# A change to a kernel

A Trainium2 kernel in raw Bass. Each change is traced through the code before it is run; then its result is given, and at the end why.

## The inputs

From the reference program:

~~~python
D_MODEL = 1024
BATCH = 1
SEQ = 256
DEPTH = 1
HEAD_DIM = 64
MIX_WIDTH = D_MODEL
FOX_WIDTH = MIX_WIDTH // 2
SB_WIDTH = MIX_WIDTH - FOX_WIDTH
N_FOX_HEADS = FOX_WIDTH // HEAD_DIM
N_SB_HEADS = SB_WIDTH // HEAD_DIM
IN_PROJ_WIDTH = 3 * FOX_WIDTH + 3 * SB_WIDTH + N_FOX_HEADS
Q_BLOCK = 128
N_MEM = 256
N_XATTN_HEADS = 4
XATTN_HEAD_DIM = D_MODEL // N_XATTN_HEADS
N_GROUPS = 4
EXPERTS_PER_GROUP = 4
N_EXPERTS = N_GROUPS * EXPERTS_PER_GROUP
TOP_K_IN_GROUP = 2
D_FF_EXPERT = D_MODEL // 4
EPS = 1e-6
DEPTH_2 = 2
GRID_W = 64
CTX_LEN = 256
F_GROUPS = 4
F_GROUP_DIM = D_MODEL // 16
F_WIDTH = F_GROUPS * F_GROUP_DIM
M_HEADS = 4
M_HEAD_DIM = 3 * D_MODEL // 32
M_WIDTH = M_HEADS * M_HEAD_DIM
M_CHUNK = 64
K_CONV = 5
A_HEADS = 4
A_NOPE = 64
A_ROPE = 32
A_V = 3 * D_MODEL // 32
A_WIDTH = A_HEADS * A_V
Q_LORA = D_MODEL // 4
KV_LORA = D_MODEL // 8
ROPE_THETA = 10000.0
MLP_HIDDEN = 4 * D_MODEL
MIX_WIDTH_2 = F_WIDTH + M_WIDTH + A_WIDTH
_drawn_inputs = setup_inputs
def setup_inputs(seed=0):
    out = dict(first_inputs(seed))
    for name, value in second_inputs(seed + 1).items():
        if name != "x":
            out[name + "_2"] = value
    return out
def setup_inputs(seed=0):
    import zlib
    import numpy as np
    out = dict(_drawn_inputs(seed))
    spreads = {}
    factors = {'norm_fox_out': 2.827,
     'norm_sb_out': 2.868,
     'norm_xattn': 8.0,
     'norm_mem': 8.0,
     'norm_ffn': 3.016,
     'b_router_group': 64.0,
     'b_router_expert': 6.702,
     'norm_final': 2.692,
     'g_norm1_2': 8.0,
     'g_norm2_2': 4.611,
     'g_mlstm_2': 27.814,
     'g_q_norm_2': 8.0,
     'g_kv_norm_2': 8.0}
    for name, (base, spread) in spreads.items():
        noise = np.random.default_rng([zlib.crc32(name.encode()), seed]).standard_normal(out[name].shape)
        drawn = base * np.exp(spread * noise) if base else spread * noise
        out[name] = __import__('jax').numpy.asarray(drawn.astype(out[name].dtype))
    for name, factor in factors.items():
        out[name] = (out[name] * factor).astype(out[name].dtype)
    return out
~~~

## The kernel

This version passes the check below. Parts that the changes do not touch are left out, as marked.

~~~python
from contextlib import ExitStack
import numpy as np
import concourse.bass as bass
from concourse import mybir
F32 = mybir.dt.float32
F32R = mybir.dt.float32r
ALU = mybir.AluOpType
ACT = mybir.ActivationFunctionType
AX_X = mybir.AxisListType.X
P = 128
D = 1024
KT = D // P
# ... lines 13 to 19 left out
MH = 4
MD = 96
RD = 32
# ... lines 23 to 33 left out
LAYER_PIECES = 1 + N_IN2 + N_OUT2 + N_UPDN
# ... lines 35 to 43 left out
S_L = S_MOE + N_MOE
# ... lines 45 to 51 left out
for _l in range(NL):
# ... lines 53 to 65 left out
for _l in range(NL):
# ... lines 67 to 71 left out
LOOPED = ("n1_1", "fin2")
# ... lines 73 to 80 left out
for _l in range(NL):
# ... lines 82 to 100 left out
OUT_NORMS = [_name for _name, _, _ in NORM_LIST if _name not in V_N and _name not in ("fin1", "ctx")]
def value_count(name, step):
    return V_AT[name] + (_HEAD_STEPS.index(step) if name.startswith("y_") else step) + 1
def normed(name):
    if name == "xattn":
        return JOBS.emptied(JOBS.number("xq", 3))
# ... lines 107 to 133 left out
for _i, (_kind, _n) in enumerate(SEQ + [(None, 0)]):
# ... lines 135 to 166 left out
MOD_LATE = MOD_OUT2 + 6
# ... lines 168 to 174 left out
UNITS = [("fox", h, None) for h in range(NF)] + [("xat", h, None) for h in range(NX)]
for _l in range(NL):
    if _l == 0:
        UNITS += [(f"mctx{_l}", h, None) for h in range(MH)]
    UNITS += [(f"mlat{_l}", h, q) for h in range(MH) for q in range(TB)]
UNIT0 = {}
for _i, _u in enumerate(UNITS):
    UNIT0.setdefault(_u[0], _i)
class Jobs:
    def __init__(self):
        self.first, self.engines, self.counted = {}, [], []
    def add(self, phase, count, engine, counted=True):
        self.first[phase] = len(self.engines)
        self.engines += [engine] * count
        self.counted += [counted] * count
    def number(self, phase, j=0):
        return self.first[phase] + j
    def full(self, n):
# ... lines 193 to 198 stand in the diff
JOBS = Jobs()
for _phase, _count, _engine in [("qk", 8, "act"), ("v", 4, "act"), ("xkv", 8, "act"), ("out1", 4, "dve"),
                                ("xq", 4, "dve"), ("xo", 4, "dve")]:
    JOBS.add(_phase, _count, _engine)
# ... lines 203 to 215 stand in the diff
        def S(name):
            if name not in sems:
                sems[name] = stack.enter_context(nc.semaphore(name))
            return sems[name]
        base = (nc.sbuf_base + 31) // 32 * 32
        top = [0]
        def at(name, shape, off, dtype=F32):
            n = int(np.prod(shape[1:]))
            return nc.alloc_sbuf_tensor_at(name, list(shape), dtype, offset=base + 4 * off)
# ... lines 225 to 232 left out
        uh = at("uh", [P, KT, 2 * T], uh_at, F32R)
# ... lines 234 to 258 left out
        w0 = take(16464)
# ... lines 260 to 281 left out
        hidh = at("hidh", [P, 2, T], w0 + 4608, F32R)
        hidl = at("hidl", [P, 2, T], w0 + 5120, F32R)
        pick = at("pick", [P, TB, 3 * P], w0 + 5632, F32R)
        place = at("place", [P, 3, T], w0 + 6400, F32R)
        count_up = at("count_up", [P, 3 * P], w0 + 7168)
# ... lines 287 to 293 stand in the diff
        hq = at("hq", [P, 4, MD], w0 + 3072)
        hy = at("hy", [P, 4, MD], w0 + 3456)
        qc = at("qc", [P, 6, 512], w0 + 4160)
        qc3 = at("qc3", [MD, 2, 512], w0 + 7232)
        mv = at("mv", [P, 4, MH, MD + 1], w0 + 8256)
        mo = at("mo", [P, 3, 512], w0 + 9808)
# ... lines 300 to 305 left out
        cq = at("cq", [P, 2, 512], w0 + 14416)
        ckv = at("ckv", [P, 512], w0 + 15440)
        kr = at("kr", [MD, 512], w0 + 15952)
# ... lines 309 to 320 left out
        rows = [rows_buf[32 * d:32 * d + MH] for d in range(2)]
        pair = [stack.enter_context(nc.psum_tensor(f"pair{i}", [P, 1024], F32)) for i in range(4)]
        bank = [pair[i // 2][:, 512 * (i % 2):512 * (i % 2) + 512] for i in range(8)]
# ... lines 324 to 341 left out
        def tab(name, rows=P):
            a, n = COL[name]
            return table[0:rows, a:a + n]
# ... lines 345 to 347 left out
        ident, ones = tab("ident"), tab("ones")
        row_ident = [ident[32 * d:32 * d + MH, 32 * d:32 * d + MH] for d in range(2)]
        m_ge = tab("m_ge").rearrange("p (k t) -> p k t", k=2)
        rt_bank = bank[JOBS.number("moe_y", 3) % 4]
        gate_banks = [bank[6], bank[JOBS.number("moe_y", 2) % 4]]
        turn_banks = [bank[JOBS.number("moe_y", j) % 4] for j in range(3)] + [bank[6], bank[7], bank[5], bank[4]]
# ... lines 354 to 356 left out
        slots = route[:, 64:82].rearrange("p (g c) -> p g c", g=3)
# ... lines 358 to 374 left out
        def sm_parts(i):
            kind, _, q = UNITS[i]
# ... lines 377 to 395 left out
        def full(eng, phase, j=0):
            n = JOBS.number(phase, j)
            eng.wait_ge(S("job_full"), JOBS.full(n))
            return bank[n % 4]
        def emptied(ins, engine):
            ins.then_inc(S(f"job_emptied_{engine}"), 1)
        def wait_emptied(eng, phase, j):
            sem, count = JOBS.emptied(JOBS.number(phase, j))
            eng.wait_ge(S(sem), count)
# ... lines 405 to 439 left out
        def _(sp):
# ... lines 441 to 461 left out
            for t, (g, j) in enumerate(MOE_ORDER):
# ... lines 463 to 481 left out
        def _(pool):
# ... lines 483 to 505 left out
            pool.wait_ge(S("job_full"), JOBS.full(JOBS.number("v", 3)))
# ... lines 507 to 509 left out
            pool.wait_ge(S("job_full"), JOBS.full(JOBS.number("xkv", 7)))
# ... lines 511 to 514 left out
            load_w(in_w[1], MOD_IN + 1, MOD_IN)
            sem, count = JOBS.emptied(JOBS.number("moe_y", 3))
            pool.wait_ge(S(sem), count)
            load_c([in_c[:, k, :] for k in range(2)])
            pool.wait_ge(S("conv_sum"), 2)
# ... lines 520 to 525 stand in the diff
                if l == 0 and h == 3:
                    pool.wait_ge(S("ml_e"), 8)
                cols = lin_cols(l)
                pool.dma_start(rb(l, h, k, cols), ml_dram[l, :, h, cols].rearrange("(o d) t -> o d t", o=1)
# ... lines 530 to 535 stand in the diff
                pool.wait_ge(S("rows_out"), 32 * (l + 1))
                pool.wait_ge(S("gcol_full"), 2 * l + 2)
                for k in range(2):
                    row_load(l, 2, k)
                pool.wait_ge(S("job_full"), JOBS.full(JOBS.number(f"va_{l}", 3)))
# ... lines 541 to 547 left out
                sem, count = JOBS.emptied(JOBS.number(f"mo_{l}", 2))
                pool.wait_ge(S(sem), count)
                for t in range(3):
                    to = slice(RD * t, RD * (t + 1))
                    pool.tensor_copy(qc3[to, 0, :], qc[MD:P, t, :]).then_inc(S("qc_moved"), 1)
                    pool.tensor_copy(qc3[to, 1, cols], qc[MD:P, 3 + t, cols]).then_inc(S("qc_moved"), 1)
                    pool.tensor_copy(mo3[to, cols], mo[MD:P, t, cols]).then_inc(S("mo_moved"), 1)
# ... lines 555 to 559 left out
                for j in range(2):
                    pool.wait_ge(S("u_l"), U_AT[f"y_{l}"] + MH + j + 1)
                    for q in range(4):
                        for dst, src in ((uh, yfh), (ul, yfl)):
                            pool.tensor_copy(dst[MD:P, 4 * j + q, cols],
                                             src[32 * q:32 * q + 32, j, cols]).then_inc(S("y_moved"), 1)
                if l + 1 < NL:
                    pool.wait_ge(S("job_full"), JOBS.full(JOBS.number(f"out_{l}", 0)))
# ... lines 568 to 573 left out
        def _(act):
# ... lines 575 to 577 left out
            def hi_part(s, in_count, used):
                act.wait_ge(S(f"piece_in{s}"), in_count)
                act.wait_ge(S("piece_used"), used)
                act.activation(wh[:, s, :], ring[:, s, :], ACT.Copy).then_inc(S("w_hi"), 1)
            def split(to):
                while hi_at[0] <= min(to, hi_end[0] - 1):
# ... lines 584 to 588 left out
                    act.activation(part_of(wh, n), staged(n), ACT.Copy).then_inc(S("w_hi"), 1)
# ... lines 590 to 614 left out
            def round_u(name, i, parts, ready=None):
                sem, count = ready or ("u_v", value_count(name, i))
                act.wait_ge(S(sem), count)
                for hi, v, bias in parts:
                    if bias is None:
                        last = act.activation(hi, v, ACT.Copy)
# ... lines 621 to 623 left out
            def round_tiles(name, cols, steps=8):
                for k in range(steps):
                    j = k + (4 if name == "sb" else 0)
                    round_u(name, k, [(uh[:, j, cols], uv[:, j, cols], None)])
# ... lines 628 to 638 left out
            def transposed(i):
# ... lines 640 to 643 left out
                act.activation(probT[i % 2][:, 0:n], bank[6][:, 0:n], ACT.Copy).then_inc(S("sm_pt"), 1)
# ... lines 645 to 740 left out
            for c in range(8):
                act.wait_ge(S("turned_full"), c + 1)
                act.activation(tok_chunk(uh if c < 4 else ul, c % 4), turn_banks[c][:, :].rearrange("p (a t) -> p a t", a=2),
                               ACT.Copy).then_inc(S("turned"), 1)
# ... lines 745 to 758 left out
            def gathered(f):
                act.wait_ge(S("xg_full"), f + 1)
                act.activation(xgh[:, f, :], bank[6 + f % 2][:, 0:3 * P], ACT.Copy).then_inc(S("xg_hi"), 1)
            def crowd_out(g):
                act.wait_ge(S("crowd_y"), g)
                act.activation(xgh[:, :, crowd(g)], pair[3][:, :].rearrange("p (f t) -> p f t", f=KT),
                               ACT.Copy).then_inc(S("crowd_y_hi"), 1)
            for i, (kind, n) in enumerate(SEQ):
                x, last = eg[:, i % 2, :], FRONT[i][-1]
                if kind == "unit":
# ... lines 769 to 771 left out
                    if i == 0:
                        act.wait_ge(S("gate_full"), 1)
                        for j in range(2):
                            act.activation(gates[:, 2 * j:2 * j + 2, :], gate_banks[j][:, :].rearrange("p (a t) -> p a t", a=2),
                                           ACT.Copy).then_inc(S("gate_set"), 1)
# ... lines 777 to 782 left out
                    act.activation(hidh[:, i % 2, :], x, ACT.Copy).then_inc(S("moe_hi"), 1)
# ... lines 784 to 791 left out
                act.activation(x, bank[4 + i % 2][:, 0:T], ACT.Silu, scale=slots[:, g - 1, 4:5]).then_inc(S("crowd_silu"), 1)
# ... lines 793 to 797 left out
                act.activation(hidh[:, i % 2, :], bank[4 + i % 2][:, 0:T], ACT.Copy).then_inc(S("crowd_hi"), 1)
# ... lines 799 to 801 left out
            def round_ctx(k):
                round_u("c1_0", k, [(uh[:, k, CTX], uv[:, k, CTX], modv[:, 2 * k + 1:2 * k + 2])])
# ... lines 804 to 824 left out
            def round_mod(l, k2):
                first = l * 48 + (0 if k2 == 0 else 24)
                name = f"n{k2 + 1}_{l}"
                for k in range(KT):
                    parts = []
                    for which, cols in ((0, LAT), (1, CTX)):
# ... lines 831 to 833 left out
                        parts.append((uh[:, k, cols], uv[:, k, cols], modv[:, c:c + 1]))
                    round_u(name, k, parts)
            for l in range(NL):
                cols = lin_cols(l)
                n = cols.stop - cols.start
                p0 = S_L + l * LAYER_PIECES + 1
# ... lines 840 to 842 left out
                for j in range(6):
                    split(p0 + j + AHEAD)
                    if l == 0 and j == 1:
                        for t in range(4):
                            square("fin1", t, res[:, 2 * t:2 * t + 2, LAT], P, 512)
                    if l == 0 and j == 5:
# ... lines 849 to 854 stand in the diff
                    else:
                        last = act.activation(qkp[:, j, :, 2:258], b[:, :].rearrange("p (s t) -> p s t", s=2), ACT.Copy)
                    emptied(last, "act")
# ... lines 858 to 872 stand in the diff
                    act.activation(qc[:, j, cc], qc[:, j, cc], ACT.Silu).then_inc(S("conv_done"), 1)
                act.preload_act_table_set("natural_log_exp_and_others")
                for j in range(2):
                    split(p0 + 13 + j + AHEAD)
                    b = full(act, f"cq_{l}", j)
                    emptied(act.activation(cq[:, j, cols], b[:, 0:n], ACT.Copy), "act")
                split(p0 + 15 + AHEAD)
                b = full(act, f"ckv_{l}", 0)
                emptied(act.activation(ckv[:, :], b[:, :], ACT.Copy), "act")
                wait_emptied(act, f"ckv_{l}", 0)
                if l == 0:
                    for j in range(2):
                        square("cq_0", j, cq[:, j, :], P, 512)
                else:
                    square("cq_1", 0, cq[:, :, LAT], P, 512)
                for j in range(2):
                    split(p0 + 16 + j + AHEAD)
                    b = full(act, f"pf_{l}", j)
                    if l == 0 and j == 0:
                        act.wait_ge(S("mod_used"), MOD_OUT2)
                    emptied(act.activation(pf[:, j, cols], b[:, 0:n], ACT.Copy), "act")
                for d in range(2):
# ... lines 895 to 897 left out
                    act.activation(gcol[:, d, :, :], bank[4 + d][:, 0:16].rearrange("p (a b) -> p a b", a=4),
                                   ACT.Copy).then_inc(S("gcol_in"), 1)
                def spectrum(s, phase):
                    sc = slice(cols.start + s * T, cols.start + (s + 1) * T)
                    for ft in range(2):
                        b = full(act, f"{phase}{s}_{l}", ft)
                        if phase == "fa":
                            last = act.activation(fa[:, ft, :, :], b[:, :].rearrange("p (a t) -> p a t", a=2), ACT.Copy)
                        else:
                            last = act.activation(yf[:, ft, sc], b[:, 0:T], ACT.Copy)
                        emptied(last, "act")
# ... lines 909 to 918 left out
                for h in range(MH):
                    b = full(act, f"uq_{l}", h)
                    emptied(act.activation(qa[:, h, cols], b[0:MD, 0:n], ACT.Copy, scale=MD ** -0.5), "act")
                for h in range(MH):
                    b = full(act, f"kn_{l}", h)
                    emptied(act.activation(ka[0:64, h, :], b[0:64, :], ACT.Copy), "act")
                for j in range(4):
                    b = full(act, f"va_{l}", j)
                    emptied(act.activation(va[:, j, :], b[:, 0:384], ACT.Copy), "act")
# ... lines 928 to 933 left out
                def round_y(i):
                    if i < MH:
                        round_u(f"y_{l}", i, [(uh[0:MD, i, cols], ya[:, i, cols], None)],
                                ("sm_out", UNIT0[f"mlat{l}"] + TB * (i + 1)))
                    else:
                        j = i - MH
                        round_u(f"y_{l}", i, [(yfh[:, j, cols], yf[:, j, cols], None)],
                                JOBS.emptied(JOBS.number(f"fy1_{l}" if l == 0 else f"fy0_{l}", j)))
                def head_round(h):
                    round_u(f"y_{l}", MH + 2 + h, [(uh[0:MD, MH + h, cols], gate_of(h)[:, cols], None)])
# ... lines 944 to 952 left out
                def head_scale(h):
                    if h:
                        act.wait_ge(S("ml_turned"), l * MH + h)
                    for q in qts:
                        last = act.activation(hy[:, q, :], hq[:, q, :], ACT.Copy, scale=hroot[:, q:q + 1])
                    last.then_inc(S("ml_y"), 1)
                def exps(h, kb):
                    t = 4 * (l * MH + h) + kb
                    for d in range(2):
                        if kb >= 2 or l == 0:
                            act.wait_ge(S("ml_arg"), ml_args(l, h, kb, d))
                        else:
                            act.wait_ge(S(f"rb_in{h}_{kb}"), 16 * (l + 1))
# ... lines 966 to 1044 left out
        def _(pe):
# ... lines 1046 to 1052 left out
            def claim(phase, j=0):
                n = JOBS.number(phase, j)
                if n >= 4:
                    sem, count = JOBS.emptied(n - 4)
                    pe.wait_ge(S(sem), count)
                return bank[n % 4]
# ... lines 1059 to 1070 left out
            def prod_t(o, n, c0, w, xh, xl, start, stop, **flags):
                h, lo = (x[:, n % RING, c0:c0 + w] for x in (wh, wl))
                mm(o, xh, h, start=start, stop=False, **flags)
                mm(o, xh, lo, start=False, stop=False, **flags)
                return mm(o, xl, h, start=False, stop=stop, **flags)
            def finish(ins):
                ins.then_inc(S("job_full"), 1)
# ... lines 1078 to 1080 left out
            def norm(name, p, n):
# ... lines 1082 to 1090 left out
                slots = [3] if name in LOOPED or steps == 1 else [3, (steps - 1) % 2]
# ... lines 1092 to 1416 left out
            def crowd_down(i):
# ... lines 1418 to 1422 left out
                for m in range(2):
                    parts(BACK[i][m])
                    x = slice(m * P, (m + 1) * P)
                    for c in range(2):
                        last = prod_t(bank[6 + c], BACK[i][m], c * 512, 512, hidh[:, i % 2, x], hidl[:, i % 2, x],
# ... lines 1428 to 1466 left out
            for l in range(NL):
                cols = lin_cols(l)
                n = cols.stop - cols.start
                p0 = S_L + l * LAYER_PIECES + 1
                if l:
                    norm(f"n1_{l}", P, 2 * T)
                def tiles_of(phase, j, p, width, cc):
                    b = claim(phase, j)
                    w = cc.stop - cc.start
                    parts(p)
                    for k in range(KT):
                        last = prod(b[0:width, 0:w], p, k, uh[:, k, cc], ul[:, k, cc], k == 0, k == KT - 1, m=width)
                    finish(last)
                if l == 0:
                    outs = [(lambda: bank[4], P, "ml_g_full"), (lambda: claim("mqk_0", 0), P, "job_full"),
                            (lambda: claim("mqk_0", 1), P, "job_full")]
                    parts(p0 - 1)
                    pe.wait_ge(S("w_lo"), p0 + 2)
                    def half(ready, cc, j, k):
                        o, m, _ = outs[j]
                        pe.wait_ge(S("u_l"), U_AT[ready] + k + 1)
                        return prod(o[:, cc], p0 - 1 + j, k, uh[:, k, cc], ul[:, k, cc], k == 0, k == KT - 1, m=m,
# ... lines 1489 to 1498 left out
                    for k in range(KT):
                        for j in range(3):
                            if k == KT - 1 and j:
                                begun.append(p0 - 1 + j)
# ... lines 1503 to 1505 left out
                else:
                    b = [claim(f"mqk_{l}", j) for j in range(2)]
                    together(f"n1_{l}", p0 - 1, [(bank[4][:, :], P, ALL, True, "ml_g_full"),
                                                 (b[0][:, :], P, ALL, True, "job_full"),
                                                 (b[1][:, :], P, ALL, True, "job_full")])
                for j in range(2, 6):
                    if l == 0 and j == 4:
                        norm("fin1", P, T)
                    tiles_of(f"mqk_{l}", j, p0 + j, P, ALL if j < 3 else cols)
                banks = [claim(f"mv_{l}", j) for j in range(4)]
                for s in range(4):
                    parts(p0 + 6 + s)
# ... lines 1518 to 1539 stand in the diff
                        for k, r in enumerate((0, 4)):
                            last = mm(bank[4 + d][:, 16 * k + kb * MH:16 * k + (kb + 1) * MH],
                                      rows[d][:, r, kb * P:(kb + 1) * P], row_ident[d], start=True, stop=True)
                    last.then_inc(S("gcol_full"), 1)
                cn = tab("cn").rearrange("p (b n) -> p b n", b=2)
                sn = tab("sn").rearrange("p (b n) -> p b n", b=2)
                def spectrum(s, phase):
                    c0 = cols.start + s * T
                    for ft in range(2):
                        b = claim(f"{phase}{s}_{l}", ft)
                        wait_emptied(pe, f"pf_{l}" if phase == "fa" else f"fa{s}_{l}", ft)
# ... lines 1551 to 1557 left out
                        finish(last)
# ... lines 1559 to 1574 left out
                for h in range(MH):
                    b = claim(f"uq_{l}", h)
                    for k in range(2):
                        last = mm(b[0:MD, 0:n], uq[:, k, h * MD:(h + 1) * MD], cq[:, k, cols],
                                  start=(k == 0), stop=(k == 1))
                    finish(last)
                for h in range(MH + 1):
                    b = claim(f"rot_{l}", h)
# ... lines 1583 to 1588 stand in the diff
                for h in range(MH):
                    b = claim(f"kn_{l}", h)
                    finish(mm(b[0:64, :], ukv[:, h * 64:(h + 1) * 64], ckv[:, :], start=True, stop=True))
                for j in range(4):
                    b = claim(f"va_{l}", j)
                    finish(mm(b[:, 0:384], ckv[:, j * P:(j + 1) * P], ukv[:, 256:640], start=True, stop=True))
# ... lines 1595 to 1617 left out
                def values(h, kb):
                    kk = 4 * (l * MH + h) + kb
                    pe.wait_ge(S("ml_p"), kk + 1)
                    for d in range(2):
                        b = bank[mlb(l, 2 * (h % 2) + d)]
                        for q in ml_tiles(l, kb, d):
                            opens = kb == 0 and q == ml_tiles(l, 0, d)[0]
                            last = mm(b[:, q * (MD + 1):(q + 1) * (MD + 1)], sq[:, 2 * (kb % 2) + d, q * P:(q + 1) * P],
                                      mv[:, kb, h, :], start=opens, stop=(kb == 3),
                                      skip_group_check=True)
                    last.then_inc(S("ml_v"), 1)
                def head_turn(h):
# ... lines 1630 to 1632 left out
                    for q in range(cols.start // P, 4):
                        last = pe.transpose(bank[6 + h % 2][0:MD, q * P:(q + 1) * P], hy[:, q, :], ident)
                    last.then_inc(S("ml_turned"), 1)
                for j in range(4):
                    claim(f"mlstm_{l}", j)
                keys(0, 0)
                for t, (h, kb) in enumerate(ML_STEPS):
# ... lines 1640 to 1645 left out
                    values(h, kb)
                s = p0 + N_IN2
                def output(b, m, k):
                    if m < 2:
                        pe.wait_ge(S("u_l"), U_AT[f"y_{l}"] + (k + 1 if k < MH else k + 3))
                    return prod(b[:, 0:n], s + m, k, uh[:, k, cols], ul[:, k, cols], k == 0, k == KT - 1)
                pe.wait_ge(S("ml_sum"), l * MH + MH - 1)
                pe.wait_ge(S("y_moved"), 16 * (l + 1))
                early = [bank[JOBS.number(f"out_{l}", m) % 4] for m in range(2)]
# ... lines 1655 to 1662 left out
                for m in range(2):
                    if m:
                        begun.append(s + m)
                    finish(output(early[m], m, KT - 1))
                for m in range(2, KT):
                    b = claim(f"out_{l}", m)
# ... lines 1669 to 1671 left out
                    finish(last)
                norm(f"n2_{l}", P, n)
                for half, name in enumerate("ab"):
                    pu = p0 + N_IN2 + N_OUT2 + half * 32
                    b0 = JOBS.number(f"up{name}_{l}")
                    e_dve, e_act = JOBS.emptied(b0 - 1)[1], JOBS.emptied(b0)[1]
                    if half == 0:
                        together(f"n2_{l}", pu, [(claim(f"upa_{l}", j)[:, 0:n], P, cols, True, "job_full")
                                                 for j in range(3)])
                        b = claim(f"upa_{l}", 3)
                        parts(pu + 3)
                        for k in range(KT):
                            last = prod(b[:, 0:n], pu + 3, k, uh[:, k, cols], ul[:, k, cols], k == 0, k == KT - 1)
# ... lines 1685 to 1713 left out
        def _(dve):
            ch = Chain(dve, "dve_step")
            tt, ts, stt = dve.tensor_tensor, dve.tensor_scalar, dve.scalar_tensor_tensor
# ... lines 1717 to 1845 left out
            ts(crow[:, 0, :], bank[6][0:NF, 0:T], tab("b_forget", NF), None, ALU.add).then_inc(S("fox_f"), 1)
# ... lines 1847 to 1858 left out
            dve.tensor_copy(ident_r[:, :], ident).then_inc(S("fox_c"), 1)
# ... lines 1860 to 1909 left out
            def add_to_res(phase, name, first, mods, gain, hi, lo, v):
                for s in range(4):
# ... lines 1912 to 1917 left out
                    dve.wait_ge(S("job_emptied_dve"), JOBS.emptied(JOBS.number(phase, s))[1])
                    for k in (2 * s, 2 * s + 1):
                        ts(v[:, k, :], res[:, k, LAT], tab(gain)[:, k:k + 1], None, ALU.mult).then_inc(S("u_v"), 1)
# ... lines 1921 to 1956 left out
            ts(hidl[:, 1, 0:P], ones, 0.0, None, ALU.mult).then_inc(S("moe_zero"), 1)
            ts(eps2, tab("eps"), EPS, None, ALU.mult).then_inc(S("eps2_set"), 1)
# ... lines 1959 to 1968 left out
            ts(logit_rows[0:20, :], logit_rows[0:20, :], tab("b_route", 20), None, ALU.add).then_inc(S("rt_rows"), 1)
# ... lines 1970 to 1991 left out
            ts(nbest, best, -1.0, None, ALU.mult).then_inc(S("rt_max"), 1)
# ... lines 1993 to 2060 left out
            for i, (kind, n) in enumerate(SEQ):
                x, last, b = eg[:, i % 2, :], FRONT[i][-1], bank[4 + i % 2]
                if kind == "unit":
# ... lines 2064 to 2080 left out
                    if i == 1:
                        dve.wait_ge(S("slots_full"), 1)
                        for g in range(3):
                            ts(place[:, g, :], slot_of, route[:, 1 + g:2 + g], None, ALU.is_equal)
                        dve.tensor_copy(slots[:, :, 0:5], slot_sums.rearrange("p (g c) -> p g c", g=3)[:, :, 0:5]).then_inc(
# ... lines 2086 to 2094 left out
                stt(x, b[:, T:2 * T], slots[:, g - 1, n % EG:n % EG + 1], x, ALU.mult, ALU.mult).then_inc(S("crowd_v"), 1)
# ... lines 2096 to 2109 left out
            def ctx_rest(k):
                rest("c1_0", k, [(ul[:, k, CTX], uv[:, k, CTX], uh[:, k, CTX], modv[:, 2 * k + 1:2 * k + 2])])
# ... lines 2112 to 2118 left out
            for s in range(4):
                dve.wait_ge(S("moe_down"), s + 1)
                b = bank[JOBS.number("moe_y", s) % 4]
                r = res[:, 2 * s:2 * s + 2, LAT]
                emptied(tt(r, b[:, :].rearrange("p (a t) -> p a t", a=2), r, ALU.add), "dve")
# ... lines 2124 to 2135 left out
            def mod_bias(l, first=0, last=N_MOD, gains=range(2)):
                m = slice(2 * (N_MOD * l + first), 2 * (N_MOD * l + last))
                ch.link(tt(modv[:, m], modv[:, m], tab("b_mod")[:, m], ALU.add))
                for k2 in gains:
                    c = 2 * (l * 48 + 8 + 24 * k2)
                    ch.link(stt(gmod[:, 2 * l + k2, :], modv[:, c:c + 16], 1.0, tab(f"g{k2 + 1}_{l}"),
                                ALU.add, ALU.mult))
            def norm_mod(l, k2):
# ... lines 2144 to 2147 left out
                for k in range(KT):
                    vals, lows = [], []
                    for which, cols in ((0, LAT), (1, CTX)):
# ... lines 2151 to 2158 left out
                        lows.append((ul[:, k, cols], uv[:, k, cols], uh[:, k, cols], modv[:, c:c + 1]))
                    steps.append((vals, lows))
                norm(f"n{k2 + 1}_{l}", steps)
            for l in range(NL):
                cols = lin_cols(l)
                n = cols.stop - cols.start
                p0 = S_L + l * LAYER_PIECES + 1
                norm_mod(l, 0)
# ... lines 2167 to 2176 stand in the diff
                ch.link(dve.memset(qkp[:, :, :, 258:260], 0.0))
                def gate_rows(d):
                    rr = rows[d]
                    dve.wait_ge(S("ml_ln"), 2 * l + d + 1)
                    ch.link(stt(rr[:, 1, :], rr[:, 1, :], 0.0, rr[:, 2, :], ALU.min, ALU.subtract))
# ... lines 2182 to 2195 left out
                    ts(rr[:, 3, :], rr[:, 3, :], -1.0, None, ALU.mult).then_inc(S("ml_rows"), 1)
                taps = tab(f"conv_{l}").rearrange("p (h t) -> p h t", h=8)
                def conv(j):
# ... lines 2199 to 2202 left out
                    ch.link(ts(o, qkp[:, j, segs, 0:T], taps[:, j, 0:1], None, ALU.mult))
# ... lines 2204 to 2208 left out
                for j in range(16):
                    split(p0 + j + AHEAD)
# ... lines 2211 to 2230 left out
                split(p0 + 17 + AHEAD)
                g = tab(f"g_qn_{l}")
                dve.wait_ge(S("norm_rstd"), NORM[f"cq_{l}"] + 1)
                for j in range(2):
                    last = stt(cq[:, j, cols], cq[:, j, cols], g[:, j:j + 1], rstd[:, 0:n], ALU.mult, ALU.mult)
# ... lines 2236 to 2238 left out
                for h in range(MH + 1):
                    b = full(dve, f"rot_{l}", h)
                    o = qa[:, h, LAT] if h < MH else kr[:, LAT]
# ... lines 2242 to 2244 left out
                    emptied(tt(o, o, t1, ALU.add), "dve")
                dve.wait_ge(S("job_emptied_dve"), JOBS.emptied(JOBS.number(f"rot_{l}", MH))[1])
                for h in range(MH):
                    last = dve.tensor_copy(ka[64:96, h, :], kr[64:96, :])
# ... lines 2249 to 2257 left out
                def rest_y(i):
                    if i < MH:
                        rest(f"y_{l}", i, [(ul[0:MD, i, cols], ya[:, i, cols], uh[0:MD, i, cols], None)])
# ... lines 2261 to 2265 left out
                def args(h, kb):
# ... lines 2267 to 2269 left out
                    dve.wait_ge(S(f"rb_in{h}_{kb % 2}"), 16 * (l + 1))
# ... lines 2271 to 2357 left out
                for half, name in enumerate("ab"):
# ... lines 2359 to 2363 left out
                    def late_one(i, j):
                        if half == 0:
                            t, turn, g = j + j // 2, 6, MOD_LATE + j + j // 2
                        else:
                            t, turn, g = j, 4, g0 + j
                        dve.wait_ge(S(f"mod_in{t % 2}"), i * (8 * turn) + 16 * (g // 2 + 1))
# ... lines 2370 to 2420 left out
                    b0, f0 = JOBS.number(f"dn{name}_{l}"), JOBS.full(JOBS.number(f"dn{name}_{l}"))
# ... lines 2422 to 2459 left out
                    elif nxt:
# ... lines 2461 to 2467 left out
                        for j in range(2):
                            dve.wait_ge(S("job_full"), f0 + 6 + j)
                            emptied(gated(0, 6 + j, bank[(b0 + j) % 4], 5), "dve")
# ... lines 2471 to 2482 left out
def pack(inputs):
# ... lines 2484 to 2491 left out
    def moving(w, c0, c1, k, width):
        out = []
        for c in range(c0, c1, width):
            for g in range(KT // k):
                t = np.zeros((P, PIECE), np.float32)
                part = w[g * k * P:(g + 1) * k * P, c:c + width].reshape(k, P, width).transpose(1, 0, 2)
                t[:, 0:k * width] = part.reshape(P, k * width)
                out.append(t)
        return out
    def placed(groups):
        t = np.zeros((P, KT, P), np.float32)
        for c, w in groups:
            t[:, :, c:c + w.shape[1]] = w.reshape(KT, P, -1).transpose(1, 0, 2)
        return [t.reshape(P, PIECE)]
    w = f["w_in"][0]
    slots = fm(w, 0, 1024) + fm(w, 1536, 2560) + placed([(0, w[:, 3072:])]) + moving(w, 1024, 1536, 4, T) + moving(w, 2560, 3072, 4, T)
    slots += fm(f["w_xkv"][0], 0, 1024) + moving(f["w_xkv"][0], 1024, 2048, 4, T)
    slots += fm(f["w_out"][0], 0, 1024) + fm(f["w_xq"][0], 0, 1024) + fm(f["w_xo"][0], 0, 1024)
    slots += placed([(0, f["w_router_group"][0]), (4, f["w_router_expert"][0])])
    downs = [[f["w_exp_down"][0, e][m * P:(m + 1) * P, :] for m in range(2)] for e in range(NE)]
    for g in range(NG):
        for what, n in unit_pieces():
            e, m = EG * g + n // 2, n % 2
# ... lines 2515 to 2526 stand in the diff
        for k in range(KT):
            r0 = (640 if k < MH else 256) + MD * (k % MH)
            t[0:MD, :, k, :] = wo[r0:r0 + MD].reshape(MD, KT, P)
            t[MD:, :, k, :] = wo[32 * k:32 * k + 32].reshape(32, KT, P)
        slots += [t[:, m].reshape(P, PIECE) for m in range(KT)]
        wd = f["w_down_2"][l].reshape(2, 2, 8, P, KT, P).transpose(0, 4, 1, 3, 2, 5).reshape(2, 16, P, PIECE)
        for half in range(2):
            slots += fm(f["w_up_2"][l], half * FF // 2, (half + 1) * FF // 2) + list(wd[half])
    assert len(slots) == N_PIECES
    for e in range(NE):
        both = np.concatenate([f["w_exp_gate"][0, e], f["w_exp_up"][0, e]], 1).reshape(4, 2, P, 512)
        slots += list(both.transpose(0, 2, 1, 3).reshape(4, P, PIECE)) + downs[e]
    stream = np.stack(slots)
    assert stream.shape == (N_PIECES + N_MOE, P, PIECE), stream.shape
    table = np.zeros((P, N_COLS), np.float32)
    def put(name, a, rows=P):
        c, n = COL[name]
        table[0:rows, c:c + n] = a.reshape(rows, n)
# ... lines 2545 to 2549 left out
    put("ident", np.eye(P, dtype=np.float32))
# ... lines 2551 to 2554 left out
    put("m_ge", np.concatenate([np.full((P, 2, 1), BIG), np.where(t >= key, 0.0, BIG)], 2))
# ... lines 2556 to 2558 left out
    put("cdsd", np.concatenate([cd, sd], 1) / 128.0)
# ... lines 2560 to 2562 left out
    nf = RD // 4
    freqs = (np.float32(10000.0) ** (-np.arange(nf, dtype=np.float32) / np.float32(nf))).astype(np.float32)
    ang = np.zeros((RD, T), np.float32)
# ... lines 2566 to 2580 left out
    put("eps", np.full((P, 1), EPS))
    put("tiny", np.full((P, 1), 1e-37))
# ... lines 2583 to 2589 left out
    put("b_route", np.concatenate([f["b_router_group"][0], f["b_router_expert"][0]]), 20)
    put("c16", np.concatenate([f["c_2"].reshape(8, P), f["c_ctx_2"].reshape(8, P)], 0), 16)
# ... lines 2592 to 2595 left out
    for l in range(NL):
        for k2 in (1, 2):
            g = cols_of(f[f"g_norm{k2}_2"][l])
            put(f"g{k2}_{l}", np.stack([g, g], 2))
# ... lines 2600 to 2603 left out
        for t in range(6):
            c = (384 if t < 3 else 0) + np.concatenate([MD * (t % 3) + np.arange(MD), 3 * MD + RD * (t % 3) + np.arange(RD)])
            taps[:, t, :] = f["conv_qk_2"][l][:, c].T
        put(f"conv_{l}", taps)
        bg = np.zeros((P, 1), np.float32)
        for i, row in enumerate((0, 64, 32, 96)):
            bg[row:row + MH, 0] = f["b_gates_2"][l][4 * i:4 * i + MH]
        put(f"b_g_{l}", bg)
# ... lines 2612 to 2631 left out
~~~

## The check

Each version is built for the chip and then run in the instruction-level simulator with its race detector on. The run must end, and the outputs must be finite and agree with the reference within bounds. A version can fail by a data race, a semaphore race, a deadlock, NaN or inf, wrong values, a read of memory that it has not written, or a refusal by the build. The simulator fills memory that was never written with NaN and refuses most reads of bytes that still belong to an earlier tile.

## Change 1, to the kernel above

~~~diff
--- before.py
+++ after.py
@@ -193,6 +193,8 @@
         return self.counted[: n + 1].count(True)
     def emptied(self, n):
         engine = self.engines[n]
+        if engine == "none":
+            return self.emptied(n - 4)
         if engine.startswith("mlstm"):
             return "ml_sum", MH * (int(engine[-1]) + 1)
         return f"job_emptied_{engine}", self.engines[: n + 1].count(engine)
@@ -203,13 +205,13 @@
 JOBS.add("moe_y", 4, "dve", False)
 for _l in range(NL):
     _w = 2 if _l == 0 else 1
-    for _phase, _count, _engine in [("mqk", 6, "act"), ("mv", 4, "act"), ("mo", 3, "act"), ("krt", 1, "act"), ("cq", 2, "act"),
+    for _phase, _count, _engine in [("mqk", 6, "act"), ("mv", 4, "act"), ("mo", 3, "act"), ("turn", 1, "none"), ("cq", 2, "act"),
                                     ("ckv", 1, "act"), ("pf", 2, "act"),
                                     ("fa0", 2, "act"), ("fy0", 2, "act"), ("fa1", 2 * (_w - 1), "act"), ("fy1", 2 * (_w - 1), "act"),
                                     ("uq", 4, "act"), ("rot", 5, "dve"), ("kn", 4, "act"), ("va", 4, "act"),
                                     ("mlstm", 4, f"mlstm{_l}"),
                                     ("out", 8, "dve"), ("upa", MC, "act"), ("dna", 8, "dve"), ("upb", MC, "act"), ("dnb", 8, "dve")]:
-        JOBS.add(f"{_phase}_{_l}", _count, _engine, _phase != "mlstm")
+        JOBS.add(f"{_phase}_{_l}", _count, _engine, _phase not in ("mlstm", "turn"))
 def build(nc, w_stream, mod_stream, c_rows, ml_dram, table_in, small_in, x_in, mem_in, ctx_in, out):
     with ExitStack() as stack:
         sems = {}
@@ -287,7 +289,7 @@
         route = at("route", [P, 96], w0 + 7552)
         first_i = at("first_i", [P, 8], w0 + 7648, mybir.dt.int32)
         qkp = at("qkp", [P, 6, TB, 260], w0)
-        kr_t = at("kr_t", [P, 4, RD], w0 + 3120)
+        kr_in = at("kr_in", [P, 512], w0 + 3120)
         qa = at("qa", [MD, MH, 512], w0)
         ka = at("ka", [MD, MH, 512], w0 + 2048)
         ml = at("ml", [P, 6, 512], w0)
@@ -520,6 +522,12 @@
             load_w(in_w[0], MOD_IN, MOD_IN)
             for g in range(MOD_IN + 2, MOD_OUT2):
                 load_w(in_w[g % 2], g, MOD_IN)
+            def turned_keys(l):
+                pool.wait_ge(S("kr_out"), l + 1)
+                for q in range(4):
+                    pool.dma_start(kr[64 + 8 * q:72 + 8 * q, :],
+                                   kr_in[32 * q + 4:32 * q + 12, :]).then_inc(S("kr_moved"), 16)
+            turned_keys(0)
             pool.wait_ge(S("mod_used"), MOD_OUT2)
             pool.dma_start(lw[:, :], small_in[0]).then_inc(S("lw_in0"), 16)
             def row_load(l, h, k):
@@ -530,6 +538,8 @@
                                .to_broadcast([P, 2, cols.stop - cols.start])).then_inc(S(f"rb_in{h}_{k}"), 16)
             for l in range(NL):
                 cols = lin_cols(l)
+                if l:
+                    turned_keys(l)
                 for d in range(2):
                     pool.wait_ge(S("ml_rows"), 2 * l + d + 1)
                     pool.dma_start(ml_dram[l, d], rows[d][:, 3, :]).then_inc(S("rows_out"), 16)
@@ -849,6 +859,9 @@
                         root("fin1", P, T, D, sq[:, 2, 0:T])
                     if j in (2, 3):
                         log1p_rows(rows[j - 2][:, 1, :], rows[j - 2][:, 2, :], "ml_f", 2 * l + j - 1, "ml_ln")
+                    if j == 0:
+                        act.wait_ge(S("ml_g_full"), l + 1)
+                        act.activation(kr_in[:, :], bank[4][:, :], ACT.Copy).then_inc(S("kr_out"), 1)
                     b = full(act, f"mqk_{l}", j)
                     if j >= 3 and l:
                         last = act.activation(qkp[:, j, 1, 2:258], b[:, 0:T], ACT.Copy)
@@ -858,15 +871,12 @@
                 split(p0 + 9 + AHEAD)
                 for j in range(4):
                     b = full(act, f"mv_{l}", j)
-                    act.activation(kr_t[:, j, :], b[:, 384:384 + RD], ACT.Copy)
                     emptied(act.activation(mv[:, j, :, 0:MD], b[:, 0:384].rearrange("p (h d) -> p h d", h=MH), ACT.Copy),
                             "act")
                 for j in range(3):
                     split(p0 + 10 + j + AHEAD)
                     b = full(act, f"mo_{l}", j)
                     emptied(act.activation(mo[:, j, cols], b[:, 0:n], ACT.Sigmoid), "act")
-                b = full(act, f"krt_{l}", 0)
-                emptied(act.activation(kr[64:64 + RD, :], b[0:RD, :], ACT.Copy), "act")
                 for j in range(6):
                     cc = ALL if j < 3 else cols
                     act.wait_ge(S("conv_sum"), 6 * l + j + 1)
@@ -1518,22 +1528,18 @@
                     for tb in range(4):
                         for k in range(2):
                             t = slice(tb * P, (tb + 1) * P)
-                            last = prod_t(banks[tb][:, 0:416], p0 + 6 + s, k * 416, 416, uh[:, 2 * s + k, t],
+                            last = prod_t(banks[tb][:, 0:384], p0 + 6 + s, k * 384, 384, uh[:, 2 * s + k, t],
                                           ul[:, 2 * s + k, t], s + k == 0, s == 3 and k == 1)
                         if s == 3:
                             finish(last)
                 for j in range(3):
                     tiles_of(f"mo_{l}", j, p0 + 10 + j, P, cols)
-                b = claim(f"krt_{l}")
-                wait_emptied(pe, f"mv_{l}", 3)
-                for tb in range(4):
-                    last = pe.transpose(b[0:RD, tb * P:(tb + 1) * P], kr_t[:, tb, :], ident)
-                finish(last)
                 for j in range(2):
                     tiles_of(f"cq_{l}", j, p0 + 13 + j, P, cols)
                 tiles_of(f"ckv_{l}", 0, p0 + 15, P, ALL)
                 for j in range(2):
                     tiles_of(f"pf_{l}", j, p0 + 16 + j, P, cols)
+                pe.wait_ge(S("kr_out"), l + 1)
                 for d in range(2):
                     pe.wait_ge(S("ml_rows"), 2 * l + d + 1)
                     for kb in range(4):
@@ -1583,6 +1589,8 @@
                     if h < MH:
                         wait_emptied(pe, f"uq_{l}", h)
                     src = qa[:, h, LAT] if h < MH else kr[:, LAT]
+                    if h == MH:
+                        pe.wait_ge(S("kr_moved"), 64 * (l + 1))
                     finish(mm(b[0:MD, 0:T], tab("rot", MD), src, start=True, stop=True))
                 pe.wait_ge(S("norm_out"), normed(f"ckv_{l}")[1])
                 ukv = ltab("ukv")
@@ -2167,10 +2175,10 @@
                 split(p0 + 3)
                 bg = tab(f"b_g_{l}")
                 def gate_bias(d):
-                    dve.wait_ge(S("ml_g_full"), l + 1)
+                    dve.wait_ge(S("kr_out"), l + 1)
                     ri, rf = slice(32 * d, 32 * d + MH), slice(64 + 32 * d, 64 + 32 * d + MH)
-                    ts(rows[d][:, 0, :], bank[4][ri, :], bg[ri, :], None, ALU.add)
-                    ts(rows[d][:, 1, :], bank[4][rf, :], bg[rf, :], None, ALU.add).then_inc(S("ml_f"), 1)
+                    ts(rows[d][:, 0, :], kr_in[ri, :], bg[ri, :], None, ALU.add)
+                    ts(rows[d][:, 1, :], kr_in[rf, :], bg[rf, :], None, ALU.add).then_inc(S("ml_f"), 1)
                 dve.memset(qkp[:, :, :, 0:2], 0.0)
                 dve.memset(mv[:, :, :, MD:MD + 1], 1.0)
                 dve.memset(kr[0:64, :], 0.0)
@@ -2515,12 +2523,12 @@
             slots += [downs[e][m]] if what == "down" else fm(f[f"w_exp_{what}"][0, e], m * P, (m + 1) * P)
     for l in range(NL):
         w = f["w_in_2"][l]
-        slots += placed([(c, w[:, 1792 + 4 * i:1796 + 4 * i]) for i, c in enumerate((0, 64, 32, 96))])
+        slots += placed([(c, w[:, 1792 + 4 * i:1796 + 4 * i]) for i, c in enumerate((0, 64, 32, 96))] +
+                        [(32 * i + 4, w[:, 2192 + 8 * i:2200 + 8 * i]) for i in range(4)])
         def by_heads(c):
             return [placed([(0, w[:, c + MD * t:c + MD * (t + 1)]),
                             (MD, w[:, c + 3 * MD + RD * t:c + 3 * MD + RD * (t + 1)])])[0] for t in range(3)]
-        values = np.concatenate([w[:, 1024:1408], w[:, 2192:2224]], 1)
-        slots += by_heads(640) + by_heads(256) + moving(values, 0, 416, 2, 416) + by_heads(1408)
+        slots += by_heads(640) + by_heads(256) + moving(w, 1024, 1408, 2, 384) + by_heads(1408)
         slots += fm(w, 1808, 2064) + fm(w, 2064, 2192) + fm(w, 0, 256)
         wo = f["w_out_2"][l]
         t = np.zeros((P, KT, KT, P), np.float32)
~~~

### Trace

**Step 1. Hunks in order.**
- `Jobs.emptied`: a "none" engine delegates to `n - 4`.
- Job list: `krt` (act, counted) becomes `turn` (none, uncounted), still one slot.
- `kr_t` [P,4,32] at w0+3120 becomes `kr_in` [P,512] there.
- Pool: `turned_keys` makes four DMAs `kr_in` to `kr[64:96]`, sem `kr_moved`; called before the `mod_used` wait and at the top of layer 1.
- ACT: at j == 0, bank 4 is copied to `kr_in`, sem `kr_out`; the `kr_t` copies and the `krt` evacuation go.
- PE: value width 416 to 384, transposes removed, waits on `kr_out` and `kr_moved` added.
- DVE: `gate_bias` reads `kr_in` after `kr_out`.
- Packing: gate piece gains rope columns; value pieces narrow.

**Step 2. Job arithmetic.** Let `turn_l` be number N. Then mv_3 = N-4, mo = N-3..N-1, cq = N+1, N+2, ckv = N+3, pf_0 = N+4. Does pf_0 claim a free bank? `claim` calls `emptied(N)`, which returns `emptied(N-4)`, the ACT count through mv_3. Nothing uses that bank between, so this is the exact condition. cq_0 waits for mo_0, cq_1 for mo_1, ckv for mo_2, pf_1 for cq_0. ACT no longer increments for the slot, and "none" is absent from `count("act")`. PE no longer calls `finish` for it, and `_phase not in ("mlstm", "turn")` makes it uncounted. Keeping the slot preserves every later n % 4. Both layers agree.

**Step 3. Value pieces.** `moving(w, 1024, 1408, 2, 384)` has one c and g = 0..3: four pieces, each with 768 columns filled. PE reads `k * 384, 384`: k=0 gives 0..384, k=1 gives 384..768. For s=0 the row tiles are 0,1 and for s=3 they are 6,7, matching `uh[:, 2*s+k, t]`. Output is 384 fp32, 1536 bytes, inside a 2 KiB bank. ACT reads `b[:, 0:384]` as 4 by 96. The piece count is unchanged.

**Step 4. Gate piece.** Gates occupy columns 0..4, 64..68, 32..36, 96..100. Rope groups go to 4..12, 36..44, 68..76, 100..108: disjoint. `m` is P both in `outs` for layer 0 and in `together` for layer 1, so all 128 rows of bank 4 are written and unused rows are zero products. The DMA for q reads `kr_in[32q+4:32q+12]` into `kr[64+8q:72+8q]`: q=0 gives 64..72, q=2 gives 80..88, q=3 gives 88..96. Source columns 2192+8q keep their order. The old path gave `kr[64+i]` the same product with column 2192+i. Both token halves are covered: layer 1's `together` uses ALL. The values agree.

**Step 5. Bank 4.** Could ACT's read meet a PE write? ACT waits `ml_g_full` >= l+1. PE's printed next write of bank 4 is the gcol transfer, now after `pe.wait_ge(S("kr_out"), l + 1)`. The bank of `norm("fin1")` is in left-out lines; however, before it at j == 4 PE has claimed mqk_2 and mqk_3, while the mqk_4 claim follows. Is ACT's read ordered before that norm? The norm needs ACT's `square("fin1")` data, issued at j == 1 after the copy in ACT's strict FIFO, and `root` comes later still. That orders its matmuls behind the read. DVE no longer touches bank 4 here, so there is no ACT and DVE collision on it.

**Step 6. Footprint of `kr_in`.** It spans w0+3120..3632. `qkp` holds 6·2·260 = 3120 words and ends exactly there; `qc` starts at 4160. It overlaps `ka` (2048..4096), `hq` (3072..3456) and `hy` (3456..3840). Can `ka` be written while a DMA still reads `kr_in`? PE waits `kr_moved` before the fifth rot matmul; `kn` matmuls follow it on PE, and ACT writes `ka[0:64]` only after `full(act, kn)`. DVE copies `ka[64:96]` after rot MH, also behind that wait. `hq` and `hy` come later. DVE's own reads in `gate_bias` precede `ml_rows`, which PE awaited before. Every overwrite is closed.

**Step 7. Earlier owners of those bytes.** In layer 0 the write moves earlier and is wider than `kr_t`. MoE tensors there are read by PE and DVE. The copy follows `ml_g_full`, whose last matmul waits for the last `u_l` of n1_0, which follows the moe_y additions. So those readers are behind it. The addresses of `in_w` and `in_c` are left out, and those loads do run in this window; this cannot be settled from printed lines. In layer 1, layer 0's attention and MLP reads are behind the residual that feeds n1_1.

**Step 8. `kr`.** DVE's memset covers partitions 0..64, the DMAs 64..96: disjoint. Readers are PE's rot matmul, after `kr_moved` >= 64 or 128, and DVE after `full(dve, rot)`, thus transitively after the DMAs. Four DMAs share one semaphore, and the Trainium skill's DMA page warns that intermediate counts prove nothing; the wait is for the whole 64, and layer 1's four start only after layer 0's 64 was consumed through the chain. The memset precedes `ml_rows` on DVE, which PE waits on.

**Step 9. Pool queue deadlock?** `turned_keys(0)` waits `kr_out` 1 after all loads below MOD_OUT2 are issued. `kr_out` needs bank 4's product, hence n1_0; its modulation does not come from any later pool item. Then `lw` loads, needed by uq. Can the earlier loads stall on rot? ACT's pf_0 already waits `mod_used` MOD_OUT2, so those finish before rot. Layer 1: `kr_out` 2 precedes `ml_rows`, which pool awaits next anyway. No cycle.

**Step 10. DVE now waiting on ACT.** ACT's copy stands after `split(p0 + AHEAD)` and before mqk_0. That split may need `piece_used` from PE, and PE needs low parts. DVE ran `split(p0 + 3)` before `gate_bias`, so PE can finish the first group and start piece p0+2. The exact call site is left out, but the copy depends on no `ml_f`; ACT meets `log1p_rows` only at j == 2. No cycle is visible.

**Step 11. Operand legality.** `ts` reads SBUF `kr_in[ri]` with `bg[ri]` on the same start partition (0, 32, 64 or 96), one tensor input plus a pointer scalar, so it is not itself the two-tensor instruction of the Vector page's hazard. ACT's copy is PSUM fp32 to SBUF fp32. The DMAs keep fp32 and take partitions from dim 0. The removed `wait_emptied(pe, mv, 3)` served `kr_t`; pf_0's claim restates it.

**Step 12. Weighing.** No fault is found. The riskiest access is the enlarged `kr_in`, read by DMA under the later `ka`; it is closed by `pe.wait_ge(S("kr_moved"), 64 * (l + 1))`. The residue is the unseen placement of the modulation buffers. The forecast is a pass.

Verdict before the run: it passes the check (chance of passing: 85 in 100).

### Result

The version passed the check.

## Why change 1 passed

A near version failed with a data race:

~~~text
PsumBankConflict: PSUM bank conflict (core 0): DVE READ(pair2) and the earlier Activation READ(pair2) both use PSUM bank 4, partitions 0-31, and nothing orders them: the earlier instruction is Activation instruction #855 and engine DVE is only synchronized with Activation instructions through #851.
Prior Instruction I-3277 : ACT Activation wait:S[ml_g_full]>=2 out=[dt.float32@kr_in_105_set:[[512, 128], [1, 512]]] in=[dt.float32@pair2_set:[[1024, 128], [1, 512]], 0, 1, 0] func=ActivationFunctionType.Copy  update:S[kr_out]++1
[cut]
~~~

From that version to this one:

~~~diff
--- before.py
+++ after.py
@@ -860,4 +860,7 @@
                     if j in (2, 3):
                         log1p_rows(rows[j - 2][:, 1, :], rows[j - 2][:, 2, :], "ml_f", 2 * l + j - 1, "ml_ln")
+                    if j == 0:
+                        act.wait_ge(S("ml_g_full"), l + 1)
+                        act.activation(kr_in[:, :], bank[4][:, :], ACT.Copy).then_inc(S("kr_out"), 1)
                     b = full(act, f"mqk_{l}", j)
                     if j >= 3 and l:
@@ -866,7 +869,4 @@
                         last = act.activation(qkp[:, j, :, 2:258], b[:, :].rearrange("p (s t) -> p s t", s=2), ACT.Copy)
                     emptied(last, "act")
-                    if j == 1:
-                        act.wait_ge(S("ml_g_full"), l + 1)
-                        act.activation(kr_in[:, :], bank[4][:, :], ACT.Copy).then_inc(S("kr_out"), 1)
                 split(p0 + 9 + AHEAD)
                 for j in range(4):
@@ -2176,8 +2176,8 @@
                 bg = tab(f"b_g_{l}")
                 def gate_bias(d):
-                    dve.wait_ge(S("ml_g_full"), l + 1)
+                    dve.wait_ge(S("kr_out"), l + 1)
                     ri, rf = slice(32 * d, 32 * d + MH), slice(64 + 32 * d, 64 + 32 * d + MH)
-                    ts(rows[d][:, 0, :], bank[4][ri, :], bg[ri, :], None, ALU.add)
-                    ts(rows[d][:, 1, :], bank[4][rf, :], bg[rf, :], None, ALU.add).then_inc(S("ml_f"), 1)
+                    ts(rows[d][:, 0, :], kr_in[ri, :], bg[ri, :], None, ALU.add)
+                    ts(rows[d][:, 1, :], kr_in[rf, :], bg[rf, :], None, ALU.add).then_inc(S("ml_f"), 1)
                 dve.memset(qkp[:, :, :, 0:2], 0.0)
                 dve.memset(mv[:, :, :, MD:MD + 1], 1.0)
~~~

Bank 4 holds the gate product, and the new rope columns ride in the same bank, so two consumers now need it: ACT's copy into `kr_in` and DVE's `gate_bias`. In the near version both waited on `ml_g_full` only, and DVE read `bank[4][ri, :]` itself. In layer 1 neither read waited for the other. The message names that pair: an Activation read of pair2, writing `kr_in` at `wait:S[ml_g_full]>=2` (layer 1), and a DVE read on bank 4, partitions 0-31, "nothing orders them". The PSUM page gives the rule: two engines on one bank and quadrant at once collide, reads against reads included.

Here ACT alone reads the bank. `act.activation(kr_in[:, :], bank[4][:, :], ACT.Copy).then_inc(S("kr_out"), 1)` follows the `ml_g_full` wait, and `gate_bias` waits for `kr_out` >= l + 1 and reads `kr_in[ri, :]` and `kr_in[rf, :]` in SBUF.

PE's next printed write into bank 4, the gcol products, follows `pe.wait_ge(S("kr_out"), l + 1)`. The copy at j == 0 stands ahead of the `log1p_rows` calls at j 2 and 3, which need `ml_f` from `gate_bias`; the near version's copy at j == 1 already stood ahead of them.

The trace in hindsight. The deciding step is 5: "DVE no longer touches bank 4 here", with PE's next printed write behind `kr_out`. Step 10 adds that the copy needs no `ml_f` and that, with DVE waiting on ACT, no cycle is visible. Step 12 ranks the `kr_in` overlap as riskiest, while the near run broke on bank 4, which step 5 had closed. Steps 5, 7 and 10 lean on left-out lines: the norm's bank, the addresses of `in_w` and `in_c`, and the call site of `gate_bias`. Step 9 asserts without a line that the modulation of n1_0 needs no later Pool item. The pass settles these for the simulated run; a run on a chip is not run.

To carry over. When a change gives a PSUM bank a second consumer on another engine, check that the two reads are ordered with each other, not merely that each waits for the matmul; here one engine evacuates the bank and the other reads the SBUF copy behind its semaphore.
